# A change to a kernel

A Trainium2 kernel in Tile. Each change is traced through the code before it is run; then its result is given, and at the end why.

## The inputs

From the reference program:

~~~python
D_MODEL = 2048
BATCH = 1
SEQ = 256
DEPTH = 1
N_META = 16
POOL_WIDTH = D_MODEL // 2
POOL_WINDOWS = (2, 4, 8, 16)
N_POOL_GROUPS = len(POOL_WINDOWS)
POOL_GROUP_DIM = POOL_WIDTH // N_POOL_GROUPS
CONV_WIDTH = D_MODEL // 2
CONV_KERNEL = 31
D_FF = 4 * D_MODEL
IN_COLS = POOL_WIDTH + 2 * CONV_WIDTH + 2 * D_MODEL
RMS_EPS = 1e-6
LN_EPS = 1e-5
kernel_name = "hybrid_pool_conformer_gated_block"
_drawn_inputs = setup_inputs
def setup_inputs(seed: int = 0) -> dict:
    key = jax.random.key(seed)
    ks = jax.random.split(key, 24)
    f32 = jnp.float32
    n = lambda k, shape, s: jax.random.normal(k, shape, f32) * s
    gain = lambda k, shape: 1.0 + 0.05 * jax.random.normal(k, shape, f32)
    return {
        "x": jax.random.normal(ks[0], (BATCH, SEQ, D_MODEL), f32),
        "meta": n(ks[1], (N_META, D_MODEL), 1.0),
        "g_pre_mix": gain(ks[2], (DEPTH, D_MODEL)),
        "w_in": n(ks[3], (DEPTH, D_MODEL, IN_COLS), D_MODEL ** -0.5),
        "w_pool_grp": n(ks[4], (DEPTH, N_POOL_GROUPS, POOL_GROUP_DIM, POOL_GROUP_DIM), POOL_GROUP_DIM ** -0.5),
        "pool_scale": gain(ks[5], (DEPTH, POOL_WIDTH)),
        "w_pool_out": n(ks[6], (DEPTH, POOL_WIDTH, D_MODEL), POOL_WIDTH ** -0.5),
        "w_dw": n(ks[7], (DEPTH, CONV_KERNEL, CONV_WIDTH), CONV_KERNEL ** -0.5),
        "b_dw": n(ks[8], (DEPTH, CONV_WIDTH), 0.02),
        "conv_ln_g": gain(ks[9], (DEPTH, CONV_WIDTH)),
        "conv_ln_b": n(ks[10], (DEPTH, CONV_WIDTH), 0.02),
        "w_conv_out": n(ks[11], (DEPTH, CONV_WIDTH, D_MODEL), CONV_WIDTH ** -0.5),
        "w_o": n(ks[12], (DEPTH, D_MODEL, D_MODEL), D_MODEL ** -0.5),
        "g_post_mix": gain(ks[13], (DEPTH, D_MODEL)),
        "g_pre_mlp": gain(ks[14], (DEPTH, D_MODEL)),
        "w_up": n(ks[15], (DEPTH, D_MODEL, D_FF), D_MODEL ** -0.5),
        "w_down": n(ks[16], (DEPTH, D_FF, D_MODEL), D_FF ** -0.5),
        "g_post_mlp": gain(ks[17], (DEPTH, D_MODEL)),
    }
def setup_inputs(seed=0):
    import zlib
    import numpy as np
    out = dict(_drawn_inputs(seed))
    spreads = {}
    factors = {'b_dw': 3.682, 'conv_ln_b': 6.905}
    for name, (base, spread) in spreads.items():
        noise = np.random.default_rng([zlib.crc32(name.encode()), seed]).standard_normal(out[name].shape)
        drawn = base * np.exp(spread * noise) if base else spread * noise
        out[name] = __import__('jax').numpy.asarray(drawn.astype(out[name].dtype))
    for name, factor in factors.items():
        out[name] = (out[name] * factor).astype(out[name].dtype)
    return out
~~~

## The kernel

This version passes the check below. Parts that the changes do not touch are left out, as marked.

~~~python
from contextlib import ExitStack
import concourse.bass as bass
import concourse.tile as tile
from concourse import mybir
from concourse.masks import make_identity
from concourse._compat import with_exitstack
F32 = mybir.dt.float32
F32R = mybir.dt.float32r
AF = mybir.ActivationFunctionType
ALU = mybir.AluOpType
PSUM = bass.MemoryType.PSUM
P = 128
CK = 4
CW = 512
RMS_EPS = 1e-6
LN_EPS = 1e-5
class Plan:
# ... lines 18 to 23 left out
    def add(self, engine, cost, f, reads=(), writes=(), late=0.0):
        i = len(self.work)
        before = set()
        for b in reads:
            if b in self.writer:
                before.add(self.writer[b])
        for b in writes:
            before.update(self.readers.get(b, ()))
            if b in self.writer:
                before.add(self.writer[b])
        for b in reads:
            self.readers.setdefault(b, []).append(i)
        for b in writes:
            self.writer[b] = i
            self.readers[b] = []
        before.discard(i)
        self.work.append((engine, cost, f, sorted(before), late))
    def order(self):
        n = len(self.work)
        after = [[] for _ in range(n)]
        for i, (_, _, _, before, _) in enumerate(self.work):
# ... lines 45 to 47 left out
        for i, (engine, cost, _, _, _) in enumerate(self.work):
# ... lines 49 to 51 left out
        for i in reversed(range(n)):
            _, cost, _, _, late = self.work[i]
# ... lines 54 to 62 left out
        for _ in range(n):
# ... lines 64 to 72 left out
            e, cost, _, _, late = self.work[best]
# ... lines 74 to 80 left out
        return sorted(range(n), key=lambda i: (start[i], i))
    def emit(self):
        for i in self.order():
            self.work[i][2]()
@with_exitstack
def hybrid_block(ctx: ExitStack, tc: tile.TileContext, ins: dict, out: bass.AP):
# ... lines 87 to 89 left out
    T, D = x.shape
    M = meta.shape[0]
    L = M + T
    NT = T // P
    KD = D // P
    w_in = ins["w_in"][0]
    w_grp = ins["w_pool_grp"][0]
    NG, GD, _ = w_grp.shape
    w_pool_out = ins["w_pool_out"][0]
    w_conv_out = ins["w_conv_out"][0]
    w_o = ins["w_o"][0]
# ... lines 101 to 103 left out
    TAPS, CC = w_dw.shape
# ... lines 105 to 110 left out
    const = ctx.enter_context(tc.tile_pool(name="const", bufs=1))
    big = ctx.enter_context(tc.tile_pool(name="big", bufs=1))
    raws = ctx.enter_context(tc.tile_pool(name="raws", bufs=3))
    parts = ctx.enter_context(tc.tile_pool(name="parts", bufs=1))
    tmp = ctx.enter_context(tc.tile_pool(name="tmp", bufs=2))
    psA = ctx.enter_context(tc.tile_pool(name="psA", bufs=6, space=PSUM))
    psB = ctx.enter_context(tc.tile_pool(name="psB", bufs=2, space=PSUM))
    def f32(ap):
        return ap.bitcast(F32)
    def acc_tile(name):
        return psA.tile([P, CW], F32, tag="acc", name=name)
    def misc_tile(name):
        return psB.tile([P, CW], F32, tag="misc", name=name)
    ctx.enter_context(tc.manual_schedule())
    pending = []
    late = []
# ... lines 127 to 129 left out
    def flush(n=0):
        while len(late) > n:
            late.pop(0)()
    def drain(us=None):
        credit["us"] += us or 0.0
        while pending and (us is None or credit["us"] >= pending[0][0]):
            cost, f = pending[0]
            if f is late and late:
                if us is not None:
                    break
                flush()
            pending.pop(0)
# ... lines 142 to 148 left out
    def columns(w, k0, nk, c0, shape=(CK, CW)):
        ck, cw = shape
        return [(w[(k0 + kc) * P:(k0 + kc + ck) * P, c0:c0 + cw]
                 .rearrange("(k p) c -> p k c", p=P), shape) for kc in range(0, nk, ck)]
    NB = D // CW
    G0 = PW + 2 * CC
    HALF = (2 * CK, CW // 2)
    HALF_CW = CW // 2
    stream = []
    for h in range(CC // HALF_CW):
        for c0 in (PW, PW + CC):
            stream += columns(w_in, 0, KD, c0 + h * HALF_CW, HALF)
    for h in range(PW // HALF_CW):
        stream += columns(w_in, 0, KD, h * HALF_CW, HALF)
    standing_chunks = set()
    for n in range(2 * D // CW):
        stream += columns(w_in, 0, KD, G0 + n * CW)
    stream.append((w_grp.rearrange("g (k p) c -> p (g k) c", p=P), (NG * GD // P, GD)))
# ... lines 167 to 175 stand in the diff
    stream += columns(w_up, 0, KD, 0)
# ... lines 177 to 195 stand in the diff
        n = at["n"]
# ... lines 197 to 208 stand in the diff
        for n_, queue in first if n < FIRST else ((rows, nc.sync),):
            sl = slice(i, i + n_)
            queue.dma_start(raw[:, sl, :], src[:, sl, :])
            i += n_
        def high(sl):
            nc.scalar.copy(hi[:, sl, :], raw[:, sl, :])
        def low(sl):
            nc.vector.tensor_sub(lo[:, sl, :], raw[:, sl, :], f32(hi[:, sl, :]))
        def piece(i):
            def f():
                sl = slice(i * k, (i + 1) * k)
# ... lines 220 to 229 stand in the diff
    def fetch(ahead=2):
        for c in range(ahead + 1):
            if c == len(opened) and at["n"] < len(stream):
                open_chunk()
            if c < len(opened):
                split_pieces(c)
        flush()
        return opened.pop(0)[:2]
    ident = const.tile([P, P], F32, name="ident")
    make_identity(nc, ident)
    ones = const.tile([P, P], F32, name="ones")
    nc.gpsimd.memset(ones, 1.0)
    warm = const.tile([P, 1], F32, name="warm")
    def warm_up(func):
        nc.scalar.activation(warm, ones[:, 0:1], func)
    const.tile([P, 3 * LINE], F32, name="shift")
    x_in = big.tile([P, NT, D], F32, tag="k8", bufs=2, name="x_in")
    m_in = big.tile([M, D], F32, tag="a", name="m_in")
    xv = x.rearrange("(t p) d -> p t d", p=P)
    XB = D // CW
    cols, n_cols = {}, 0
    for name in ("g_pre_mix", "pool_scale", "b_dw", "conv_ln_g", "conv_ln_b", "g_pre_mlp"):
        cols[name] = n_cols
        n_cols += ins[name].shape[1] // P
    vecs = const.tile([P, n_cols], F32, name="vecs")
    def load_rows(queue, *names):
        rows = tmp.tile([48, P], F32, tag="g", name=f"rows_{names[0]}")
# ... lines 257 to 283 left out
    ssq = const.tile([P, NT + 1, XB], F32, name="ssq")
# ... lines 285 to 288 left out
        for _ in range(n):
# ... lines 290 to 292 left out
    def meta_tokens():
        pt = acc_tile("xm")[:, :KD * M].rearrange("p (k m) -> p k m", k=KD)
# ... lines 295 to 304 left out
    def x_tile(k):
        pt = acc_tile(f"xt_{k}")[:, :T]
# ... lines 307 to 313 left out
    def sq_tile(b, t):
        sl = slice(b * CW, (b + 1) * CW)
        junk = tmp.tile([P, CW], F32, tag="junk", bufs=1, name=f"sqx_{b}_{t}")
        src, n = (x_in[:, t, sl], P) if t < NT else (m_in[:, sl], M)
# ... lines 318 to 328 left out
        nc.vector.reduce_sum(tot, ssq, axis=mybir.AxisListType.X)
# ... lines 330 to 343 left out
        for t, lo_, n in [(NT, 0, M)] + [(t, M + t * P, P) for t in range(NT)]:
# ... lines 345 to 352 left out
    def mm2_high(acc, hi, act, k, cs, start, ts=slice(0, T), stop=False):
        off = act.shape[3] - T
        nc.tensor.matmul(acc.rearrange("p (a t) -> p a t", a=2)[:, :, ts], hi[:, k[0], cs],
                         act[:, k[1], :, off + ts.start:off + ts.stop], start=start, stop=stop,
                         skip_group_check=True)
    def mm2_low(acc, lo, act, k, cs, stop=False):
# ... lines 359 to 362 left out
        mm2_high(acc, hi, act, k, cs, first, stop=last)
        mm2_low(acc, lo, act, k, cs, stop=last)
    def acc_tiles(name, n=CW // P):
        return [acc_tile(f"acc_{name}_{j}") for j in range(n)]
    def project(act, nk, evac, name, mm=mm2, width=CW, shape=HALF, fill=0.0):
        ck, cw = shape
        accs = [acc[:, :width] for acc in acc_tiles(name, cw // P)]
        for kc in range(nk // ck):
# ... lines 371 to 386 left out
    def split(dst, k, src):
        def f():
            nc.scalar.copy(dst[:, k, 0, :], src)
            nc.vector.tensor_sub(dst[:, k, 1, :], src, f32(dst[:, k, 0, :]))
        late.append(f)
# ... lines 392 to 399 left out
            def f():
                c = conv["c"][:, q, :]
                nc.vector.scalar_tensor_tensor(c, conv["a"][:, q, i:i + T], taps[:, q, i:i + 1],
                                               c, op0=ALU.mult, op1=ALU.add)
# ... lines 404 to 410 left out
        def f(j, acc):
            q = j0 + j
            g = tmp.tile([P, L], F32, tag="g", name=f"g_{q}")
            nc.vector.tensor_mul(g, acc[:, :L], rb)
            def gated():
                nc.scalar.activation(g, g, AF.Sigmoid)
                nc.vector.tensor_mul(conv["a"][:, q, PAD:], gv.pop(0), g)
                pending.extend(conv_tile(q))
            late.append(gated)
# ... lines 420 to 428 left out
    accs = [acc[:, :L] for acc in acc_tiles("v0", HALF_CW // P)]
# ... lines 430 to 439 left out
        for j, acc in enumerate(accs):
# ... lines 441 to 448 left out
        for j, acc in enumerate(accs):
            evac_v(j, acc)
    def tap_columns():
        rows_to_columns(*other_rows)
        pt = misc_tile("taps_t")
# ... lines 454 to 465 left out
    items = [square_item(s_) for s_ in squares]
# ... lines 467 to 472 left out
    z = big.tile([P, KP, L], F32, tag="s1", name="z")
    GK = GD // P
    def evac_z(j0):
        def f(j, acc):
            nc.vector.tensor_mul(z[:, j0 + j, :], acc[:, :L], rb)
# ... lines 478 to 484 left out
    def pool_items(g):
        w = 1 << g
        src = level(g - 1)[:, GK:, :] if g else z
        dst = level(g)
        lo_ = 2 * w - 1
        q0 = g * GK
        box = {}
        def add(q):
            def f():
                nc.vector.tensor_add(dst[:, q:q + GK, lo_:], src[:, q:q + GK, lo_:],
                                     src[:, q:q + GK, lo_ - w:L - w])
            return f
        def diff():
            box["dm"] = dm = tmp.tile([P, GK, T], F32, tag="junk", bufs=1, name=f"dm_{g}")
# ... lines 499 to 502 left out
        def low():
            nc.vector.tensor_sub(d[:, q0:q0 + GK, 1, :], box["dm"], f32(d[:, q0:q0 + GK, 0, :]))
# ... lines 505 to 524 left out
    QW = 4
# ... lines 526 to 528 left out
        def f():
            c = conv["c"][:, q:q + QW, :]
            nc.vector.tensor_sub(c, c, wide(ln["mean"]))
            late.append(lambda: nc.scalar.activation(ln["sq"][:, q:q + QW, :], c, AF.Square))
        return f
    def ln_root():
# ... lines 535 to 541 left out
        late.append(root)
# ... lines 543 to 547 left out
    pending += [(0.2, ln_root), FETCH, (1.8, ln_newton)]
    def block_t(acc, hi, lo, act, kc, nk, t, ks=range(CK)):
        ts_ = slice(t * P, (t + 1) * P)
        for k in ks:
            kk = kc * CK + k
            for n, (a_, w_) in enumerate(((0, hi), (0, lo), (1, hi))):
                nc.tensor.matmul(acc, act(kk)[:, a_, ts_], w_[:, k, :],
                                 start=kk == 0 and n == 0, stop=kk == nk - 1 and n == 2)
    after = []
    def project_t(act, nk, evac, name, fill=0.0):
        accs = acc_tiles(name, NT)
        for kc in range(nk // CK):
            hi, lo = fetch()
            for t, acc in enumerate(accs):
                block_t(acc, hi, lo, act, kc, nk, t)
                if kc == nk // CK - 1:
                    evac(t, acc)
                if fill:
# ... lines 566 to 581 stand in the diff
    def u_of(k):
        return u[:, k, :, M:]
    def evac_gate(b, n):
        def f(t, acc):
            late.append(lambda: nc.scalar.activation(sg[b][:, t, block(n)], acc, AF.Sigmoid,
                                                     scale=sc["r"][:, t:t + 1]))
        return f
    for b in range(2):
        sg[b] = big.tile([P, NT, D], F32, tag=f"s{b}", name=f"sg{b}")
        for n in range(NB):
            project_t(u_of, KD, evac_gate(b, n), f"gate{b}{n}", fill=2.5)
    y = big.tile([P, KP, 2, T], F32R, tag="k8", bufs=2, name="y")
    hi, lo = fetch()
    for g in range(NG):
        for j in range(GK):
            q = g * GK + j
            acc = (acc_tile if q < KP - 2 else misc_tile)(f"acc_grp_{q}")[:, :T]
            for k in range(GK):
                mm3(acc, hi, lo, d, (g * GK + k, g * GK + k), slice(j * P, (j + 1) * P),
                    k == 0, k == GK - 1)
            nc.scalar.activation(y[:, q, 0, :], acc, AF.Copy, scale=col("pool_scale", q))
            nc.vector.scalar_tensor_tensor(y[:, q, 1, :], acc, col("pool_scale", q),
                                           f32(y[:, q, 0, :]), op0=ALU.mult, op1=ALU.subtract)
    drain(2.0)
    def ln_out():
        ln["out"] = big.tile([P, KC, 2, T], F32R, tag="k8", bufs=2, name="s_act")
    def ln_items(q0):
        c = conv["c"][:, q0:q0 + QW, :]
        sig = ln["sq"][:, q0:q0 + QW, :]
        def normed():
            nc.vector.tensor_mul(c, c, wide(ln["r"]))
            def affine():
                for q in range(q0, q0 + QW):
                    g_b = dict(scale=col("conv_ln_g", q), bias=col("conv_ln_b", q))
# ... lines 616 to 618 left out
            late.append(affine)
        def swish():
            nc.vector.tensor_mul(c, c, sig)
            late.append(lambda: nc.scalar.copy(ln["out"][:, q0:q0 + QW, 0, :], c))
        def low():
            nc.vector.tensor_sub(ln["out"][:, q0:q0 + QW, 1, :], c,
                                 f32(ln["out"][:, q0:q0 + QW, 0, :]))
        return [(1.1, f) for f in (normed, swish, low)]
    def ln_act():
        a_, b_ = ln_items(0), ln_items(QW)
        pending[0:0] = [a_[0], b_[0], FETCH, a_[1], b_[1], FETCH, a_[2], b_[2]]
    pending += [(0, ln_out), (0, ln_act)]
    def evac_pool(n):
        def f(t, acc):
            nc.vector.tensor_mul(sg[0][:, t, block(n)], acc, sg[0][:, t, block(n)])
        return f
    def y_of(k):
        return y[:, k, :, :]
    for n in range(NB):
        project_t(y_of, KP, evac_pool(n), f"po{n}", fill=2.4)
    drain()
# ... lines 640 to 675 stand in the diff
            self.v, self.q, self.r = (const.tile([P, NT, 1], F32, name=f"{n}_{name}")
                                      for n in "vqr")
        def start(self, t):
            nc.vector.reduce_sum(self.v[:, t], self.ssq[:, t, :NB - 1], axis=mybir.AxisListType.X)
            nc.vector.tensor_scalar(self.v[:, t], self.v[:, t], 1.0 / D, RMS_EPS,
                                    op0=ALU.mult, op1=ALU.add)
        def steps(self, t, last=None):
            v, q, r = self.v[:, t], self.q[:, t], self.r[:, t]
            def root():
                nc.vector.scalar_tensor_tensor(v, self.ssq[:, t, NB - 1:] if last is None else last,
                                               1.0 / D, v, op0=ALU.mult, op1=ALU.add)
                nc.scalar.activation(q, v, AF.Sqrt)
            def newton1():
                nc.vector.reciprocal(r, q)
                nc.vector.scalar_tensor_tensor(q, r, v, r, op0=ALU.mult, op1=ALU.mult)
            def newton2():
                nc.vector.tensor_scalar(q, q, -0.5, 1.5, op0=ALU.mult, op1=ALU.add)
                nc.vector.tensor_mul(r, r, q)
            return root, newton1, newton2
        def finish(self, t):
            for f in self.steps(t):
                f()
    norm1 = Norm("mix")
    norm3 = Norm("mlp")
    def square_of(src, norm, t, n, scale=1.0):
# ... lines 701 to 722 stand in the diff
        for i in range(nk):
            for t in range(n):
                nc.tensor.transpose(pt[:, i, t * P:(t + 1) * P],
                                    h1[:, t0 + t, (k0 + i) * P:(k0 + i + 1) * P], ident)
        sl = slice(t0 * P, (t0 + n) * P)
        def high():
            for i in range(nk):
                nc.scalar.activation(u2[:, k0 + i, 0, sl], pt[:, i, :], AF.Copy,
                                     scale=col("g_pre_mlp", k0 + i))
        def low(i):
            nc.vector.scalar_tensor_tensor(
                u2[:, k0 + i, 1, sl], pt[:, i, :], col("g_pre_mlp", k0 + i),
# ... lines 735 to 748 stand in the diff
    norm1.finish(0)
    for n in range(2):
        residual(0, n)
    last_block(0)
    def both(parts):
        high, low = parts
# ... lines 755 to 764 stand in the diff
    chain[0]()
    high()
    residual(0, 2)
    for i, f in enumerate(chain[1:]):
        f()
        low(i)
    for i in range(len(chain) - 1, CK):
# ... lines 772 to 779 stand in the diff
                kk = kc * CK + k
                mm2_high(acc, ups[kc][0], u2, (k, kk), slice(j * P, (j + 1) * P),
                         t == 0 and kk == 0, slice(t * P, (t + 1) * P))
    def up_low(kc):
        for k in range(CK):
            for j, acc in enumerate(accs):
                mm2_low(acc, ups[kc][1], u2, (k, kc * CK + k), slice(j * P, (j + 1) * P))
    up_high(0, 0)
    both(u2_tiles(0, 1, 2 * CK, CK))
    up_high(1, 0)
    parts_ = u2_tiles(1, 1, 0, CK)
    residual(1, 1)
    both(parts_)
    up_high(2, 0)
    both(u2_tiles(1, 1, CK, CK))
    residual(1, 2)
# ... lines 796 to 802 stand in the diff
    up_high(1, 1)
    up_low(1)
    open_chunk()
    split_pieces(0)
    for k0 in (3 * CK, 3 * CK + 2):
        high, low = u2_tiles(0, NT, k0, 2)
        high()
        low(0)
        low(1)
    up_high(2, 1)
    up_low(2)
    hi, lo = fetch()
    flush()
    A1, A2, S3, S1 = range(4)
    S2, S4 = 2, 3
    KH = PF // (2 * P)
    forms = []
    for b in range(2):
        room = big.tile([P, b * LINE + KD * T], F32R, tag=f"s{b}", name=f"forms_{b}")
        forms.append(room[:, b * LINE:].rearrange("p (f k a t) -> p f k a t", f=4, k=KH, a=2))
    F_raw = big.tile([P, 2 * NT * D // 2], F32, tag="k8", bufs=2, name="F_raw")
    F = F_raw[:, :NT * D // 2].rearrange("p (t n c) -> p t n c", t=NT, n=2)
    Q = F_raw[:, NT * D // 2:].rearrange("p (f k t) -> p f k t", f=4, k=KH)
    S3Q, S1Q, S4Q, SQ = range(4)
    S2Q = S3Q
    room_of = {}
    for b, tag in enumerate("ac"):
        room_of[b] = big.tile([P, CK * CW], F32, tag=tag, name=f"raw_{tag}")
    for b in range(3):
        room_of[2 + b] = raws.tile([P, CK * CW], F32, tag="raw", name=f"raw_m{b}")
# ... lines 833 to 838 left out
    plan = Plan()
    FIRST_PIECE = "U1a0 U1a1 U1b0 R U1b1 P1 X1 X3"
    PIECE = "U1a0 U1a1 P1 X1 U1b0 U1b1 X3"
    NEXT = "U0a0+ P5 X2 P6 X4 P7 U0a1+ P3 U0b0+ P2 U0b1+ P4"
    LAST_PIECE = "U1a0 U1a1 Y1 U1b0 U1b1 X1 Y3 Y2 Y4 X2 X3 X4"
    steps = []
    for i in range(NP):
        text = (FIRST_PIECE + " " + NEXT if i == 0 else
                PIECE + " " + NEXT if i < NP - 1 else LAST_PIECE)
        steps += [(s[:-1], i + 1) if s[-1] == "+" else (s, i) for s in text.split()]
    products = [s for s in steps if s[0] != "R"]
# ... lines 850 to 856 left out
    def source(what, i):
        if what[0] == "U":
            h, pr, c = int(what[1]), "ab".index(what[2]), int(what[3])
            return columns(w_up, c * HALF[0], HALF[0], i * PF + h * CW + pr * HALF_CW, HALF)[0]
        h, n = AT[what]
        return columns(w_down, (i * 2 + h) * KH, KH, n * CW)[0]
    def raw_of(s, i):
        return (RAW_OF.get(s, s), i)
    uses = []
    for m_, (s, i) in enumerate(products):
        if m_ >= len(opened):
            if s in SUM_FOR:
                uses.append((m_, "sum", [(r, i) for r in SUM_FOR[s]]))
            uses.append((m_, "split", [raw_of(s, i)]))
    last_use = {}
    to_load = []
    for n, (_, _, raws_) in enumerate(uses):
        for r in raws_:
            if r not in last_use:
                to_load.append(r)
            last_use[r] = n
    free_rooms = list(room_of)
    room_at = {}
    def load(r):
        src, (rows, width) = source(*r)
        room = room_at[r] = free_rooms.pop(0)
        plan.add("SP", 3.2, lambda: nc.sync.dma_start(
            room_of[room].rearrange("p (k c) -> p k c", k=rows), src),
            writes=(f"raw{room}",), late=2.0)
    def loads():
# ... lines 887 to 894 stand in the diff
            done = len(last_use_order) - len(uses)
            _, what, raws_ = uses.pop(0)
            rooms = [room_at[r] for r in raws_]
            names = [f"raw{r}" for r in rooms]
            if what == "sum":
                a_, b_ = (room_of[r][:, :CK * CW] for r in rooms)
                plan.add("DVE", 2.29, lambda: nc.vector.tensor_add(a_, a_, b_),
                         reads=names, writes=names[:1])
            else:
# ... lines 904 to 918 stand in the diff
                plan.add("DVE", 2.29, low, reads=names + [f"hi{q}"], writes=(f"lo{q}",))
            for r in raws_:
                if last_use[r] == done:
                    free_rooms.append(room_at[r])
            loads()
    last_use_order = list(uses)
    ssq2 = const.tile([P, NT, NB], F32, name="ssq2")
    r2 = const.tile([P, NT], F32, name="r2")
    box2 = {}
    def square_h1(t, n):
        return lambda: square_of(h1[:, t, block(n)], ssq2, t, n)
    def mean2():
        box2["v"] = v = tmp.tile([P, NT], F32, tag="tot", name="tot2")
        nc.vector.reduce_sum(v, ssq2, axis=mybir.AxisListType.X)
        nc.vector.tensor_scalar(v, v, 1.0 / D, RMS_EPS, op0=ALU.mult, op1=ALU.add)
    def root2():
        box2["q"] = tmp.tile([P, NT], F32, tag="rs", bufs=1, name="rs_q_2")
        nc.scalar.activation(box2["q"], box2["v"], AF.Sqrt)
    def diag2():
        rsqrt(r2, box2["q"], box2["v"])
        box2["diag"] = []
        for t in range(NT):
            dg = tmp.tile([P, P], F32, tag="g", name=f"diag2_{t}")
            nc.vector.tensor_scalar_mul(dg, ident, r2[:, t:t + 1])
            box2["diag"].append(dg)
    def rows2():
        for t in range(NT):
            nc.tensor.matmul(banks["b"][:, t * P:(t + 1) * P], ones, box2["diag"][t],
                             start=True, stop=True)
    def up_pair(h, pr, i, accs, acc_names, s_name, s_tile):
        box = {}
        def half(j):
            def f():
                box[j] = tmp.tile([P, T], F32, tag="v", bufs=5, name=f"half_{h}{pr}{j}_{i}")
                nc.scalar.copy(box[j], accs[j][:, :T])
            return f
        def total(j):
            def f():
                if j == 0:
                    box["s"] = s_tile().rearrange("p (j t) -> p j t", j=2)
                nc.vector.tensor_add(box["s"][:, j, :], box[j], accs[j][:, T:])
# ... lines 960 to 963 left out
        rest = (h, pr, i, s_name, box)
# ... lines 965 to 969 left out
    def relu_squared(h, pr, i, s_name, box):
        ks = slice(2 * pr, 2 * pr + 2)
# ... lines 972 to 979 left out
        def a_(f):
# ... lines 981 to 983 left out
        A = f"A{h}{pr}"
        plan.add("ACT", 0.75, square, reads=(s_name,), writes=(s_name,))
        if i < NP - 1 and h == 0:
            plan.add("ACT", 0.42, lambda: nc.scalar.copy(q_(S1Q), a_(A2)),
                     reads=(s_name,), writes=(f"q1{pr}",))
            plan.add("DVE", 0.42, lambda: nc.vector.tensor_sub(q_(S3Q), a_(A1), a_(A2)),
                     reads=(s_name,), writes=(f"q3{pr}",))
        elif i < NP - 1:
            plan.add("DVE", 0.42, lambda: nc.vector.tensor_sub(q_(S1Q), q_(S1Q), a_(A2)),
                     reads=(s_name, f"q1{pr}"), writes=(f"q1{pr}",))
            plan.add("DVE", 0.42, lambda: nc.vector.scalar_tensor_tensor(
                q_(S2Q), q_(S3Q), -1.0, a_(A2), op0=ALU.mult, op1=ALU.subtract),
                reads=(s_name, f"q3{pr}"), writes=(f"q3{pr}",))
            plan.add("DVE", 0.42, lambda: nc.vector.tensor_add(q_(S4Q), a_(A1), q_(S2Q)),
                     reads=(s_name, f"q3{pr}"), writes=(f"q4{pr}",))
        def dst(part):
            return G[:, A1:A2 + 1, ks, part, :]
        def src():
            return box["s"].rearrange("p j (f t) -> p f j t", f=2)
        plan.add("ACT", 0.68, lambda: nc.scalar.copy(dst(0), src()), reads=(s_name,), writes=(A,))
        plan.add("DVE", 0.70, lambda: nc.vector.tensor_sub(dst(1), src(), f32(dst(0))),
                 reads=(s_name, A), writes=(A + "l",))
# ... lines 1006 to 1013 left out
    def split_form(b, f, name, q, q_name):
        G = forms[b]
        src = [f"{q_name}{pr}" for pr in range(2)]
        plan.add("ACT", 0.68, lambda: nc.scalar.copy(G[:, f, :, 0, :], Q[:, q]),
                 reads=src, writes=(name,))
        plan.add("DVE", 0.70, lambda: nc.vector.tensor_sub(
            G[:, f, :, 1, :], Q[:, q], f32(G[:, f, :, 0, :])),
            reads=src + [name], writes=(name + "l",))
# ... lines 1022 to 1033 left out
    def down(acc, box, h, f, start, stop, cs=slice(0, CW)):
# ... lines 1035 to 1041 left out
    BANK = {"P1": "a", "P6": "a", "P7": "a", "P4": "a", "P5": "b", "P3": "b", "P2": "b"}
    OPENS = ("P1", "P5", "P2")
    GIVES = {"P1": (0, 0, 1, True), "P2": (0, 0, 1, False), "P3": (0, 1, 1, False),
# ... lines 1045 to 1047 left out
        t, n, sign, first_ = GIVES[s]
        bank, dst, name = banks[BANK[s]], F[:, t, n, :], f"F{2 * t + n}"
        def f():
            if i == 0 and first_:
                nc.vector.tensor_scalar_mul(dst, bank, float(sign))
            else:
                (nc.vector.tensor_add if sign > 0 else nc.vector.tensor_sub)(dst, dst, bank)
# ... lines 1055 to 1059 left out
        h, pr, c = int(s[1]), "ab".index(s[2]), int(s[3])
        pair = [banks["u0"], banks["u1"]]
        for j in range(2):
            def f(j=j):
                for k in range(HALF[0]):
                    kk = c * HALF[0] + k
                    mm2(pair[j], split_at[m_]["hi"], split_at[m_]["lo"], u2, (k, kk),
                        slice(j * P, (j + 1) * P), kk == 0, kk == KD - 1)
# ... lines 1068 to 1088 left out
            plan.add("DVE", 0.69, lambda t=t, name=name: nc.vector.tensor_add(
                F[:, t, n, :], F[:, t, n, :], banks[name]), reads=(name, blk), writes=(blk,))
# ... lines 1091 to 1096 left out
        def f():
            for k in range(CK):
                kk = 3 * CK + k
                cs = slice(j * P, (j + 1) * P)
                if kk < KD - 1:
                    mm2(accs[j], hi, lo, u2, (k, kk), cs, False, False)
                else:
                    mm2_low(accs[j], lo, u2, (k, kk), cs)
                    mm2_high(accs[j], hi, u2, (k, kk), cs, False, stop=True)
# ... lines 1106 to 1117 left out
    for pr in range(2):
        up_done(0, pr, 0, accs[2 * pr:2 * pr + 2], [f"x{pr}{j}" for j in range(2)])
    m_ = 0
# ... lines 1121 to 1124 left out
            plan.add("DVE", 0.4, lambda: nc.vector.tensor_copy(rb[:, :T], banks["b"][:, :T]),
                     reads=("b",), writes=("rb",))
# ... lines 1127 to 1143 left out
        half_, room = c0 // (D // 2), (F, Fx)
# ... lines 1145 to 1147 left out
        src, name = tokens_of(t, n)
# ... lines 1149 to 1151 left out
        src, name = tokens_of(t, n)
        plan.add("DVE", 0.69, lambda: nc.vector.tensor_mul(
            dst_of(t, n * CW, (n + 1) * CW), src, g_mlp[:, block(n)]),
            reads=(name, f"raw{room_g}"), writes=(f"out{t}{n}", name if n < 2 else f"raw{room_f}"))
# ... lines 1156 to 1164 left out
    plan.add("DVE", 0.69, lambda: nc.vector.tensor_copy(Fx[:, 1, 1, :], banks["x11"]),
             reads=("x11",), writes=("rest", f"raw{room_f}"))
# ... lines 1167 to 1169 left out
            def f(dst=dst, c0=c0, c1=c1, queue=(nc.sync, nc.scalar)[n % 2]):
                nc.vector.scalar_tensor_tensor(dst, dst, norm3.r[:, t], h1[:, t, c0:c1],
                                               op0=ALU.mult, op1=ALU.add)
                queue.dma_start(ov[:, t, c0:c1], dst)
# ... lines 1174 to 1200 left out
            nc.vector.tensor_add(s_, Fx[:, 1, 1, cs], banks["ab"[e]][:, cs])
            junk = tmp.tile([P, CW], F32, tag="junk", bufs=1, name=f"sq_last_{e}")
# ... lines 1203 to 1235 left out
~~~

## The check

Each version is built for the chip and then run in the instruction-level simulator with its race detector on. The run must end, and the outputs must be finite and agree with the reference within bounds. A version can fail by a data race, a semaphore race, a deadlock, NaN or inf, wrong values, a read of memory that it has not written, or a refusal by the build. The simulator fills memory that was never written with NaN and refuses most reads of bytes that still belong to an earlier tile. Tile gives a tile its slot at its first write; tiles of one tag take their slots in the order in which the code first writes them, while other ready work may be reordered; a deadlock over slots is found when the kernel is built.

## Change 1, to the kernel above

~~~diff
--- before.py
+++ after.py
@@ -167,9 +167,8 @@
     for w, nk in ((w_pool_out, KP), (w_conv_out, KC)):
         for n in range(NB):
             stream += columns(w, 0, nk, n * CW)
-    for n in range(NB):
-        stream += columns(w_o, 0, KD, n * CW)
-    spare = {len(stream) + 1: "s0", len(stream) + 2: "s1"}
+    stream += columns(w_o, 0, 2 * CK, 0)[::-1]
+    UP0 = len(stream)
     PF = 2 * CW
     NP = FF // PF
     standing_chunks.update(range(len(stream), len(stream) + NB + 2))
@@ -177,19 +176,18 @@
     stream += columns(w_up, 0, KD, CW, HALF)
     FIRST = KD // HALF[0]
     opened = []
-    at = {"n": 0}
+    at = {"n": 0, "parts": 0}
     LINE = 16
-    PLACES = {n: (2, 1) for n in standing_chunks}
     KEYS = [f"{tag}{b}" for tag in ("lo", "hi") for b in range(3)]
     ready = {}
     def part_room(key, name):
         return parts.tile([P, CK * CW + 3 * LINE], F32R, tag=key, name=name)
     for key in KEYS:
         ready[key] = part_room(key, f"{key[:2]}_{key[2]}")
-    def part_tile(tag, n):
+    def part_tile(tag, n, standing=False):
         key = f"{tag}{n % 3}"
         room = ready.pop(key) if key in ready else part_room(key, f"{tag}_{n}")
-        place = PLACES.get(n, (1, 1))[("hi", "lo").index(tag)]
+        place = 2 if standing and tag == "hi" else 1
         shift = (place - 1 - 3 * KEYS.index(key)) % 4 * LINE
         return room[:, shift:shift + CK * CW]
     def open_chunk(first=((2, nc.sync),) * 4):
@@ -197,12 +195,9 @@
         at["n"] += 1
         src, (rows, width) = stream[n]
         raw = raws.tile([P, CK * CW], F32, tag="raw", name=f"raw_{n}")
-        if n in spare:
-            both = big.tile([P, 2, CK * CW], F32R, tag=spare[n], name=f"parts_{n}")
-            hi, lo = both[:, 0, :], both[:, 1, :]
-        else:
-            hi, lo = part_tile("hi", n), part_tile("lo", n)
-        raw, hi, lo = (t.rearrange("p (k c) -> p k c", k=rows) for t in (raw, hi, lo))
+        hi, lo = (part_tile(tag, at["parts"], n in standing_chunks) for tag in ("hi", "lo"))
+        at["parts"] += 1
+        flat, (raw, hi, lo) = raw, (t.rearrange("p (k c) -> p k c", k=rows) for t in (raw, hi, lo))
         pieces = rows if n < FIRST + 1 else 1
         k = rows // pieces
         i = 0
@@ -220,10 +215,7 @@
                 high(sl)
                 low(sl)
             return f
-        todo = [piece(i) for i in range(pieces)]
-        if n in spare:
-            todo = [lambda: high(slice(0, rows)), lambda: low(slice(0, rows))]
-        opened.append((hi, lo, todo))
+        opened.append((hi, lo, [piece(i) for i in range(pieces)], flat))
     def split_pieces(c):
         while opened[c][2]:
             opened[c][2].pop(0)()
@@ -566,16 +558,6 @@
                     drain(fill / NT)
             while after:
                 after.pop(0)()
-    def project_t_but_two(act, nk, accs):
-        n = nk // CK
-        for kc in range(n - 2):
-            hi, lo = fetch()
-            for t, acc in enumerate(accs):
-                block_t(acc, hi, lo, act, kc, nk, t)
-        return [fetch(1), fetch(0)]
-    def project_t_two(act, nk, accs, two, t):
-        for i, (hi, lo) in enumerate(two):
-            block_t(accs[t], hi, lo, act, nk // CK - 2 + i, nk, t)
     sg = [None, None]
     def block(n):
         return slice(n * CW, (n + 1) * CW)
@@ -640,36 +622,48 @@
     warm_up(AF.Sqrt)
     m = big.tile([P, LINE + KD * 2 * T], F32R, tag="um", name="m")[:, LINE:].rearrange(
         "p (k a t) -> p k a t", k=KD, a=2)
-    def to_features(n, t, mt):
-        def f():
-            pt = misc_tile(f"mt_{n}_{t}").rearrange("p (k c) -> p k c", k=CK)
+    def feature_steps(n, t, mt):
+        box = {}
+        def turn():
+            box["pt"] = pt = misc_tile(f"mt_{n}_{t}").rearrange("p (k c) -> p k c", k=CK)
             for i in range(CK):
                 nc.tensor.transpose(pt[:, i, :], mt[:, i * P:(i + 1) * P], ident)
-            dst = m[:, n * CK:(n + 1) * CK, :, t * P:(t + 1) * P]
-            nc.scalar.copy(dst[:, :, 0, :], pt)
-            nc.vector.tensor_sub(dst[:, :, 1, :], pt, f32(dst[:, :, 0, :]))
-        return f
+        dst = m[:, n * CK:(n + 1) * CK, :, t * P:(t + 1) * P]
+        def high():
+            nc.scalar.copy(dst[:, :, 0, :], box["pt"])
+        def low():
+            nc.vector.tensor_sub(dst[:, :, 1, :], box["pt"], f32(dst[:, :, 0, :]))
+            if n < 2:
+                nc.scalar.copy(A[:, t, n], box["pt"])
+        return turn, high, low
+    def mt_of(n, t):
+        return mts[:, (n * NT + t) % (CC // CW * 2), :]
     def evac_conv(n):
         def f(t, acc):
-            mt = mts[:, (n * NT + t) % (CC // CW * 2), :]
+            mt = mt_of(n, t)
             nc.vector.tensor_mul(mt, acc, sg[1][:, t, block(n)])
             nc.vector.tensor_add(mt, mt, sg[0][:, t, block(n)])
-            blocks.append(to_features(n, t, mt))
+            blocks.extend(feature_steps(n, t, mt))
         return f
     def s_act_of(k):
         return ln["out"][:, k, :, :]
+    A = big.tile([P, NT, 2, CK, P], F32, tag="a", name="A")
+    def sums_of_m():
+        a11, a12, a21, a22 = (A[:, t, h] for t in range(2) for h in range(2))
+        nc.vector.tensor_sub(a11, a11, a21)
+        nc.vector.tensor_sub(a21, a21, a22)
+        nc.vector.scalar_tensor_tensor(a22, a11, -1.0, a22, op0=ALU.mult, op1=ALU.subtract)
+        nc.vector.tensor_add(a12, a12, a22)
     mts = big.tile([P, CC // CW * 2, CW], F32, tag="c", name="mts")
     blocks = []
     for n in range(NB):
-        after += blocks
+        after += blocks + [sums_of_m] * (n == 2)
         blocks.clear()
         project_t(s_act_of, KC, evac_conv(n), f"co{n}")
-    after += blocks
     h1 = big.tile([P, NT, D], F32, tag="k8", bufs=2, name="h1")
     nc.gpsimd.dma_start(h1, xv)
-    g_mix = big.tile([P, D], F32, tag="a", name="g_mix")
-    nc.gpsimd.dma_start(g_mix, ins["g_post_mix"].broadcast_to([P, D]))
     og = big.tile([P, NT, D], F32, tag="k8", bufs=2, name="og")
+    later = {}
     class Norm:
         def __init__(self, name):
             self.ssq = const.tile([P, NT, NB], F32, name=f"ssq_{name}")
@@ -701,22 +695,250 @@
         junk = tmp.tile([P, CW], F32, tag="junk", bufs=1, name=f"sq_{norm}_{n}_{t}")
         nc.scalar.activation(junk, src, AF.Square, scale=scale, accum_out=norm[:, t, n:n + 1])
     def last_factor(dst, acc, n):
-        nc.vector.tensor_mul(dst, acc, g_mix[:, block(n)])
-    def evac_o(n):
-        def f(t, acc):
-            square_of(acc, norm1.ssq, t, n)
-            last_factor(og[:, t, block(n)], acc, n)
-            if n == NB - 2:
-                norm1.start(t)
-        return f
+        nc.vector.tensor_mul(dst, acc, later["g_mix"][:, block(n)])
     def residual(t, n):
         nc.vector.scalar_tensor_tensor(
             h1[:, t, block(n)], og[:, t, block(n)], norm1.r[:, t], h1[:, t, block(n)],
             op0=ALU.mult, op1=ALU.add)
     def m_of(k):
         return m[:, k, :, :]
-    for n in range(NB - 1):
-        project_t(m_of, KD, evac_o(n), f"o{n}")
+    plan = Plan()
+    HALVES = ("hi", "lo")
+    SA1, SA2, SA3, SA4 = ((1, 0), (1, 1), (0, 0), (0, 1))
+    B_OF = {"P1": (0, 0), "P2": (1, 0), "P3": (1, 1), "P5": (0, 0), "P6": (0, 0), "P4": (0, 0),
+            "P7": (1, 1)}
+    A_OF = {"P1": (0, 0), "P2": (0, 1), "P4": (1, 1)}
+    FORM_OF = {"P3": SA4, "P5": SA1, "P6": SA2, "P7": SA3}
+    INTO = {"P1": "a", "P2": "c00", "P3": "c01", "P5": "b", "P6": "a", "P4": "c10", "P7": "a"}
+    GIVES_O = {"P1": [(0, 0, 1)], "P6": [(0, 1, -1)], "P7": [(1, 0, 1), (1, 1, -1)],
+               "P5": [(0, 1, 1), (1, 1, 1)]}
+    PAIRS = ("P2 P1 X02 P3 P5 X12 P6 P4 X03 P7 X13", "P2 P1 P3 X02 P5 P6 P4 X03 P7 X12 X13")
+    WAITS = {(0, "P1", 0): "X02", (0, "P5", 0): "X12", (0, "P5", 1): "X12", (0, "P7", 1): "X13",
+             (1, "P1", 0): "X02"}
+    flush()
+    assert at["n"] == UP0 and len(opened) == 2
+    room_of = {b: opened[b][3] for b in range(2)}
+    room_of[2] = raws.tile([P, CK * CW], F32, tag="raw", name="raw_o2")
+    wide_room = big.tile([P, 2, CK * CW], F32, tag="s1", name="raw_o")
+    for b in range(2):
+        room_of[3 + b] = wide_room[:, b, :]
+    Sf = big.tile([P, NT, 2, CK, 2, P], F32R, tag="s0", name="forms_o")
+    free_rooms = [2, 3, 4]
+    room_at = {("B", 0, 1, 0): 0, ("B", 0, 0, 0): 1}
+    steps = [(pr, s) for pr, text in enumerate(PAIRS) for s in text.split()]
+    def raw_key(pr, s):
+        if s[0] == "P":
+            return ("B", pr) + B_OF[s]
+        return ("X", pr, int(s[2]), int(s[1]))
+    def source_o(key):
+        _, pr, kb, n = key
+        return columns(w_o, kb * CK, CK, (2 * pr + n) * CW)[0][0]
+    def room_view(room):
+        return room_of[room][:, :CK * CW].rearrange("p (k c) -> p k c", k=CK)
+    last_use, wanted = {}, []
+    for i, (pr, s) in enumerate(steps):
+        key = raw_key(pr, s)
+        last_use[key] = i
+        if s == "P4":
+            last_use[("B", pr, 1, 0)] = i
+        if key not in wanted and key not in room_at:
+            wanted.append(key)
+    wanted += [("U", n) for n in range(3)]
+    def loads_o():
+        while wanted and free_rooms:
+            key = wanted[0]
+            if key[0] == "U":
+                free_rooms.sort()
+                if free_rooms[0] > 2:
+                    return
+                src, (rows, _) = stream[UP0 + key[1]]
+            else:
+                src, rows = source_o(key), CK
+            wanted.pop(0)
+            room = room_at[key] = free_rooms.pop(0)
+            plan.add("SP", 3.2, lambda room=room, src=src, rows=rows: nc.sync.dma_start(
+                room_of[room][:, :CK * CW].rearrange("p (k c) -> p k c", k=rows), src),
+                writes=(f"raw{room}",), late=2.0)
+    def add_second(room, pr, kb):
+        src = source_o(("B", pr, kb, 1))
+        plan.add("POOL", 1.0, lambda: nc.gpsimd.dma_start(room_view(room), src, accum_op=ALU.add),
+                 reads=(f"raw{room}",), writes=(f"raw{room}",), late=9.0)
+    banks_o = {}
+    boxes = {}
+    first_p = at["parts"] - 2
+    for i in range(2):
+        boxes[i] = dict(zip(HALVES, opened[i][:2]))
+    opened.clear()
+    def split_room(i, room, rows=CK, up=False):
+        box, n, q = boxes.setdefault(i, {}), first_p + i, (first_p + i) % 3
+        raw = room_of[room][:, :CK * CW]
+        def high():
+            box["flat"] = part_tile("hi", n, up)
+            nc.scalar.copy(box["flat"], raw)
+            box["hi"] = box["flat"].rearrange("p (k c) -> p k c", k=rows)
+        def low():
+            lo = part_tile("lo", n, up)
+            nc.vector.tensor_sub(lo, raw, f32(box["flat"]))
+            box["lo"] = lo.rearrange("p (k c) -> p k c", k=rows)
+        plan.add("ACT", 1.91, high, reads=(f"raw{room}",), writes=(f"hi{q}",))
+        plan.add("DVE", 2.29, low, reads=(f"raw{room}", f"hi{q}"), writes=(f"lo{q}",))
+    def add_rooms(to, room):
+        a_, b_ = room_of[to][:, :CK * CW], room_of[room][:, :CK * CW]
+        plan.add("DVE", 2.29, lambda: nc.vector.tensor_add(a_, a_, b_),
+                 reads=(f"raw{to}", f"raw{room}"), writes=(f"raw{to}",))
+    def weights_o(i):
+        pr, s = steps[i]
+        key = raw_key(pr, s)
+        room = room_at[key]
+        if s == "P6":
+            other = room_at[("B", pr, 1, 1)]
+            add_rooms(room, other)
+            add_second(other, pr, 0)
+        if s == "P4":
+            add_rooms(room, room_at[("B", pr, 1, 0)])
+        if i >= 2:
+            split_room(i, room)
+        if s == "P1":
+            add_second(room, pr, 0)
+        for k_, last in last_use.items():
+            if last == i:
+                free_rooms.append(room_at[k_])
+        loads_o()
+    def forms_o(f):
+        dst, src, name = Sf[:, f[0], f[1]], A[:, f[0], f[1]], f"S{f[0]}{f[1]}"
+        plan.add("ACT", 0.68, lambda: nc.scalar.copy(dst[:, :, 0, :], src), reads=("A",),
+                 writes=(name,))
+        plan.add("DVE", 0.70, lambda: nc.vector.tensor_sub(dst[:, :, 1, :], src,
+                                                           f32(dst[:, :, 0, :])),
+                 reads=("A", name), writes=(name,))
+    def multiply(acc, box, form, start, stop, ks=range(CK)):
+        for k in ks:
+            for n, (a_, w_) in enumerate(((0, "hi"), (0, "lo"), (1, "hi"))):
+                nc.tensor.matmul(acc, form(k, a_), box[w_][:, k, :],
+                                 start=start and k == 0 and n == 0, stop=stop and k == CK - 1 and n == 2, skip_group_check=True)
+    def m_block(t, kb):
+        return lambda k, a_: m[:, kb * CK + k, a_, t * P:(t + 1) * P]
+    begun = set()
+    def product_o(i):
+        pr, s = steps[i]
+        q = (first_p + i) % 3
+        parts_ = [f"hi{q}", f"lo{q}"]
+        if s[0] == "X":
+            n, kb = int(s[1]), int(s[2])
+            for t in range(NT):
+                if t and pr and n:
+                    continue
+                bank = f"c{t}{n}"
+                start = (pr, bank) not in begun
+                begun.add((pr, bank))
+                plan.add("PE", 2.72, lambda t=t, start=start, bank=bank: multiply(
+                    banks_o[bank], boxes[i], m_block(t, kb), start, kb == 3),
+                    reads=parts_ + [f"m{kb}{t}"], writes=(f"{bank}",))
+            return
+        bank = INTO[s]
+        start = s in ("P1", "P5") or bank[0] == "c" and (pr, bank) not in begun
+        if bank[0] == "c":
+            begun.add((pr, bank))
+        if s in A_OF:
+            form, names = m_block(*A_OF[s]), []
+        else:
+            f = FORM_OF[s]
+            form, names = (lambda k, a_: Sf[:, f[0], f[1], k, a_, :]), [f"S{f[0]}{f[1]}"]
+        plan.add("PE", 2.72, lambda: multiply(banks_o[bank], boxes[i], form, start, True),
+                 reads=parts_ + names, writes=(bank,))
+        if s in GIVES_O:
+            give_o(pr, s, bank)
+    waiting = {}
+    def give_o(pr, s, bank):
+        j = "ab".index(bank)
+        st = og[:, j, block(NB - 1)]
+        plan.add("ACT", 0.62, lambda: nc.scalar.copy(st, banks_o[bank]), reads=(bank,),
+                 writes=(f"st{j}",))
+        for e, (t, n, sign) in enumerate(GIVES_O[s]):
+            if (pr, s, e) in WAITS:
+                waiting.setdefault((pr, WAITS[pr, s, e]), []).append((t, n, sign, j, st))
+            else:
+                add_o(pr, t, n, sign, j, st)
+    def add_o(pr, t, n, sign, j, st):
+        name = f"c{t}{n}"
+        new = (pr, name) not in begun
+        begun.add((pr, name))
+        def f():
+            dst = banks_o[name]
+            if new:
+                nc.vector.tensor_scalar_mul(dst, st, float(sign))
+            else:
+                (nc.vector.tensor_add if sign > 0 else nc.vector.tensor_sub)(dst, dst, st)
+        plan.add("DVE", 0.69, f, reads=(f"st{j}",), writes=(name,))
+    def new_banks(pr, order):
+        for name in order:
+            def f(name=name):
+                banks_o[name] = acc_tile(f"o{pr}_{name}")
+            plan.add("PE", 0.0, f, writes=(name,))
+    def m_last(t):
+        f_pe, f_hi, f_lo = feature_steps(NB - 1, t, mt_of(NB - 1, t))
+        plan.add("PE", 0.45, f_pe, writes=(f"mt{t}",))
+        plan.add("ACT", 0.62, f_hi, reads=(f"mt{t}",), writes=(f"m3{t}",))
+        plan.add("DVE", 0.69, f_lo, reads=(f"mt{t}", f"m3{t}"), writes=(f"m3{t}",))
+    def load_g_mix():
+        later["g_mix"] = g = big.tile([P, D], F32, tag="a", name="g_mix")
+        nc.gpsimd.dma_start(g, ins["g_post_mix"].broadcast_to([P, D]))
+    def evac_o(n, t, bank):
+        plan.add("ACT", 0.92, lambda: square_of(banks_o[bank], norm1.ssq, t, n), reads=(bank,),
+                 writes=("junk", f"ssq{t}"))
+        plan.add("DVE", 0.69, lambda: last_factor(og[:, t, block(n)], banks_o[bank], n),
+                 reads=(bank, "g_mix"), writes=(f"og{t}{n}",))
+    new_banks(0, ("c00", "c10", "c01", "c11", "a", "b"))
+    loads_o()
+    for f in (SA4, SA1, SA2, SA3):
+        forms_o(f)
+    plan.add("POOL", 1.0, load_g_mix, writes=("A", "g_mix"), late=3.0)
+    for i in range(2):
+        weights_o(i)
+    for i, (pr, s) in enumerate(steps):
+        for w in range(max(i, 2), min(i + 3, len(steps))):
+            if w not in boxes:
+                weights_o(w)
+        if (pr, s) == (1, "P1"):
+            new_banks(1, ("c00", "c10", "c01", "c11"))
+        product_o(i)
+        for rest in waiting.pop((pr, s), ()):
+            add_o(pr, *rest)
+        if i < NT:
+            m_last(i)
+        if pr == 0 and s == "X13":
+            for n in range(2):
+                for t in range(NT):
+                    evac_o(n, t, f"c{t}{n}")
+        if pr == 1 and s == "P7":
+            for t in range(NT):
+                evac_o(2, t, f"c{t}0")
+                plan.add("DVE", 0.4, lambda t=t: norm1.start(t), reads=(f"ssq{t}",),
+                         writes=(f"v{t}",))
+    split_room(len(steps), room_at["U", 0], CK, True)
+    at["parts"] = first_p + len(steps) + 1
+    at["n"] += 3
+    early = {}
+    def split_early(n, tag, gone):
+        raw = room_of[room_at["U", n]][:, :CK * CW]
+        def high():
+            early[n] = both = big.tile([P, 2, CK * CW], F32R, tag=tag, name=f"parts_up{n}")
+            nc.scalar.copy(both[:, 0, :], raw)
+        def low():
+            nc.vector.tensor_sub(early[n][:, 1, :], raw, f32(early[n][:, 0, :]))
+        name = f"raw{room_at['U', n]}"
+        plan.add("ACT", 1.91, high, reads=(name,), writes=[f"early{n}"] + gone)
+        if n == 2:
+            return low
+        plan.add("DVE", 2.29, low, reads=(name, f"early{n}"), writes=(f"early{n}",))
+    split_early(1, "s0", [f"S{t}{h}" for t in range(2) for h in range(2)])
+    late_low = split_early(2, "s1", ["raw3", "raw4"])
+    plan.emit()
+    last_o = [banks_o["c01"], banks_o["c11"]]
+    two = [boxes[len(steps) - 2], boxes[len(steps) - 1]]
+    ups = [(boxes[len(steps)]["hi"], boxes[len(steps)]["lo"])]
+    ups += [tuple(early[n][:, e, :].rearrange("p (k c) -> p k c", k=CK) for e in range(2))
+            for n in (1, 2)]
     u2 = m
     def u2_tiles(t0, n, k0, nk):
         pt = misc_tile(f"ht_{t0}_{k0}").rearrange("p (k c) -> p k c", k=nk)
@@ -735,14 +957,6 @@
                 f32(u2[:, k0 + i, 0, sl]), op0=ALU.mult, op1=ALU.subtract)
         return high, low
     assert NT == 2 and NB == 4 and CK == 4
-    last_o = acc_tiles("o_last", NT)
-    two = project_t_but_two(m_of, KD, last_o)
-    while len(opened) < 3:
-        open_chunk()
-    split_pieces(1)
-    split_pieces(0)
-    opened[2][2].pop(0)()
-    project_t_two(m_of, KD, last_o, two, 0)
     def last_block(t):
         last_factor(og[:, t, block(NB - 1)], last_o[t], NB - 1)
     square_of(last_o[0], norm1.ssq, 0, NB - 1)
@@ -755,10 +969,10 @@
         high()
         for i in range(CK):
             low(i)
-    block_t(last_o[1], *two[0], m_of, NB - 2, KD, 1)
-    block_t(last_o[1], *two[1], m_of, NB - 1, KD, 1, (0, 1))
+    multiply(last_o[1], two[0], m_block(1, 2), False, False)
+    multiply(last_o[1], two[1], m_block(1, 3), False, False, (0, 1))
     both(u2_tiles(0, 1, 0, CK))
-    block_t(last_o[1], *two[1], m_of, NB - 1, KD, 1, (2, 3))
+    multiply(last_o[1], two[1], m_block(1, 3), False, True, (2, 3))
     square_of(last_o[1], norm1.ssq, 1, NB - 1)
     high, low = u2_tiles(0, 1, CK, CK)
     chain = norm1.steps(1)
@@ -772,8 +986,6 @@
         low(i)
     residual(1, 0)
     accs = acc_tiles("up00")
-    ups = list(opened)
-    opened.clear()
     def up_high(kc, t):
         for k in range(CK):
             for j, acc in enumerate(accs):
@@ -796,7 +1008,7 @@
     last_block(1)
     residual(1, 3)
     residual(0, 3)
-    ups[2][2].pop(0)()
+    late_low()
     up_high(0, 1)
     up_low(0)
     both(u2_tiles(1, 1, 2 * CK, CK))
@@ -887,8 +1099,8 @@
         while to_load and free_rooms:
             load(to_load.pop(0))
     split_at = {}
-    first_n = at["n"] - len(opened)
-    for m_, (hi_, lo_, _) in enumerate(opened):
+    first_n = at["parts"] - len(opened)
+    for m_, (hi_, lo_, _, _) in enumerate(opened):
         split_at[m_] = {"hi": hi_, "lo": lo_}
     def weights(m_):
         while uses and uses[0][0] <= m_:
@@ -904,15 +1116,14 @@
                 box = split_at[m_] = {}
                 raw = room_of[rooms[0]][:, :CK * CW]
                 n, q = first_n + m_, (first_n + m_) % 3
-                if products[m_][0][0] == "U":
-                    PLACES[n] = (2, 1)
-                rows, width = HALF if products[m_][0][0] == "U" else (CK, CW)
+                up = products[m_][0][0] == "U"
+                rows = HALF[0] if up else CK
                 def high():
-                    box["flat"] = part_tile("hi", n)
+                    box["flat"] = part_tile("hi", n, up)
                     nc.scalar.copy(box["flat"], raw)
                     box["hi"] = box["flat"].rearrange("p (k c) -> p k c", k=rows)
                 def low():
-                    lo = part_tile("lo", n)
+                    lo = part_tile("lo", n, up)
                     nc.vector.tensor_sub(lo, raw, f32(box["flat"]))
                     box["lo"] = lo.rearrange("p (k c) -> p k c", k=rows)
                 plan.add("ACT", 1.91, high, reads=names, writes=(f"hi{q}",))
~~~

### Trace

1. Hunks in order.
 - Stream: `w_o` shrinks to two chunks, kb 1 then kb 0. `spare` goes and `UP0` is added.
 - Parts: slots now go by `at["parts"]`, `PLACES` becomes `standing`, and `opened` entries gain `flat`.
 - `project_t_but_two` and `project_t_two` go.
 - `feature_steps` splits the transpose into three steps and copies blocks 0 and 1 into `A` (tag "a"). `sums_of_m` forms four sums in place.
 - `g_mix` loads later, inside the plan.
 - New plan for the o-projection: rooms 0 to 4 (three "raw" tiles, two halves of tag "s1"), `Sf` (tag "s0"), banks c00, c10, c01, c11, a, b (tag "acc", 6 slots), staging in `og` block 3, accumulating DMAs, and early splits of up chunks 1 and 2.
 - Tail: `multiply` replaces `block_t` for the last two chunks, and `late_low` replaces a pop.
 - Last hunks: `first_n` and `split_at` follow `at["parts"]`.

2. Algebra. `sums_of_m` leaves A11-A21 at (0,0), A21-A22 at (1,0), A21-A22-A11 at (1,1) and A12+A21-A11-A22 at (0,1). The weights become B11+B12 (P5), +B22 (P6), +B21 (P4), and B22+B12 (P7). c01 = P3-(P1+P6)+P5 reduces to A11B12+A12B22. c10 = P4+(P1+P6+P7) reduces to A21B11+A22B21. c11 = P5-(P1+P6+P7) reduces to A21B12+A22B22. The signs in `GIVES_O` are right.

3. Do the four sums see finished blocks? At n == 2, `after += blocks + [sums_of_m] * (n == 2)` queues the six steps of n = 1 first. The queue is popped from the front and emptied by the end of `project_t`. `A` is complete when it is summed.

4. Sizes. `A` is 2·2·4·128·4 = 8192 bytes, equal to `g_mix` on the same tag. `Sf` is 4096 elements, 16 KiB, equal to `sg0`. `raw_o` is 16 KiB, equal to `sg1`. No tag grows.

5. Rooms. Steps 0 to 10 are P2 P1 X02 P3 P5 X12 P6 P4 X03 P7 X13; steps 11 to 21 are P2 P1 P3 X02 P5 P6 P4 X03 P7 X12 X13. First loads: X02→2, B(1,1)→3, X12→4. w2 frees 2 for X03, w5 frees 4 for X13, and w7 frees 0 and 1 for pair 1's B(1,0) and B(0,0). w8 gives 2 to B(1,1), w9 gives 3 to X02, w10 gives 4 to X03, and w14 gives 3 to X12. w17 gives 0 to X13 and 1 to U0, w19 gives 2 to U1, and w21 gives 0 to U2. Every `room_at[key]` exists before it is read.

6. Could an accumulating DMA overtake the split it must follow? `add_second` reads and writes `raw{room}`. For pair 1 it is planned after `split_room`, and for pair 0 the splits precede the plan. Its next reader (P5's split) reads the same name. The Trainium skill (DMA bandwidth page) allows accumulate only from the GpSimd queue, and this one is issued there.

7. Parts. Weights i+3 are planned at iteration i+1, after product i read `hi{q}` and `lo{q}`. U0 takes index first_p+22, and `at["parts"] = first_p + len(steps) + 1` makes the next open use +23. Slots rotate cleanly.

8. Staging. `st0` is written at steps 1, 6, 9, 12, 16 and 19. Its deferred reads fall after steps 2, 10 and 14, each before the next write. `st1` is written at 4 and 15, with deferred reads after 5. Nothing is overwritten early.

9. Banks, pair 0. `new_banks(0, ...)` runs before all products. c00: P2 starts it, then X02, `add_o` of P1, X03. c10: X02 starts it, then P4, X03, P7's add. c01: P3 starts it. c11: X12 starts it. Matmuls onto DVE sums need set bits. The Trainium skill's PSUM page states that VectorE writes leave the bits alone and that a matmul without `first_mm` adds where they are set. They were set by a 512-column start, so these add.

10. Banks, pair 1. Where does the swap to new tiles sit against the first product? The loop says `if (pr, s) == (1, "P1"): new_banks(1, ("c00", "c10", "c01", "c11"))`. `PAIRS[1]` begins "P2 P1", so step 11 is (1, "P2") and the swap is planned only at step 12. At step 11 `INTO["P2"]` is c00, `start` is true because (1,"c00") is not in `begun`, and the pair is then added.

11. Could the plan still put the swap first? P2 is added with `writes=(bank,)`, bank "c00". The swap task for c00 is added later, also with `writes=(name,)`. `before.add(self.writer[b])` makes the swap depend on P2. `banks_o[bank]` is looked up when the lambda runs, so P2 goes to the old tile o0_c00 (after its evacuation), and then `banks_o["c00"]` becomes o1_c00. The order is fixed on every schedule.

12. What touches o1_c00 first? Step 13, P3, writes c01. Step 14, X02 with t = 0, n = 0, computes `start = (pr, bank) not in begun`, which is False for c00. So the first access of o1_c00 is a matmul with start False. P1's add to c00 is held by `WAITS` until after this X02, so no DVE write precedes it. All six acc slots were covered by earlier 512-column matmuls, so their bits are set, and the matmul adds onto bytes that o1_c00 never wrote. Those bytes belong to an earlier tile in whichever slot it gets.

13. Could reuse of o0_c00's slot rescue the numbers? It would leave P2's product physically in place, but the bytes would still be another tile's, and the accumulation reads them. In any other slot P2's product is lost and stale outputs enter block 2 of the projection.

14. The other pair-1 banks. c01's first writer is P3 at step 13 with start True, after the swap. c10's is X02 with start True. c11's is P5's `tensor_scalar_mul`, which writes all 512 columns. Its later start-False matmuls add to owned bytes with bits still set. Only c00 is broken.

15. Tail. `last_o` uses c01 and c11, both from the new tiles. X12 and X13 for t = 1 are skipped in pair 1 and done by the `multiply` calls. `early[1]` waits on all S names, `early[2]` on raw3 and raw4. `late_low` runs before `open_chunk` reuses room 0. No fault there.

16. Weighing. The one certain fault is pair 1's late bank swap: P2 fills the retired tile, and X02 accumulates into a fresh tile nobody wrote. The read of stale bytes is met at that matmul, before any output comparison. Wrong values in columns 1024 to 1535 of the projection would be the second form, if accumulation were not counted as a read. The forecast is a refused read of another tile's data.

Verdict before the run: it reads memory that it has not written, or goes out of bounds (chance of passing: 4 in 100).

### Result

The version read memory that it had not written, or went out of bounds.

~~~text
RuntimeError: Attempt to read data for psum tensor o1_c00_4023 (id: 103) accessed memory that's potentially conflicting with
  - o0_c00_3720 (line 121, id: 95)
~~~

## Trying a fix

Steps 10 to 12 of the trace found this: `o1_c00` is the tile the message says is read, at the matmul with `start` False, and `o0_c00`, the earlier tile it conflicts with, is the one P2 filled. The swap has to be planned before pair 1's first product, P2.

~~~diff
--- before.py
+++ after.py
@@ -900,5 +900,5 @@
             if w not in boxes:
                 weights_o(w)
-        if (pr, s) == (1, "P1"):
+        if (pr, s) == (1, "P2"):
             new_banks(1, ("c00", "c10", "c01", "c11"))
         product_o(i)
~~~

The four swaps now follow pair 0's evacuations, planned at (0, "X13"), and precede P2, which opens `o1_c00` with `start` True; X02 then adds to it. Each new tile follows the last use of its namesake, so six slots suffice and a deadlock is unlikely. The other pair 1 banks keep their first writers. A second fault may be hidden in the accumulating DMAs or in `c11`, seeded by the Vector engine. A pass is likely. Chance of passing: 80 in 100.

The patched version passed the check.

The patch cures the fault: P2 now writes the tile that X02 adds to. It adds no needless order and gives up nothing; no other printed place needs mending. "precede P2" holds for all four swaps in planning order, but only the one for `c00` is tied to P2 by name. The pass shows neither feared second fault, in the accumulating DMAs or in `c11`; the patched version was not run on a chip.

## Why change 1 failed

The rule that decides is from the stated check and the message: most reads of bytes that belong to another tile are refused, as this one was, and a matmul without start reads what it adds to. Before the change, `project_t` called `acc_tiles` ahead of its first matmul and kept that list, so no name could change tiles inside a sum.

As for a chip, PSUM tiles are padded to one bank, so a conflict means the same bank. There P2's product lies intact with its bits set, and the Trainium skill's PSUM page says that such a matmul adds. X02 would therefore likely add to the right partial sum (not run), though the code would rely on that slot coincidence.

The trace in hindsight. Steps 10 to 12 decided it. Step 13 left the slot open; the message settles it, since the new tile overlaps the one that P2 had just filled. Step 16 is false in "Wrong values in columns 1024 to 1535 of the projection would be the second form": with that slot P2's 512 columns remain and X02 adds to them, so likely no wrong values follow. Recounting gives the same algebra, the same 22 steps, the room order, the staging writes at 1, 6, 9, 12, 16, 19 and at 4, 15, and the part indices. In step 6, "for pair 0 the splits precede the plan" holds only for the DMA planned at P1; the one planned at P6 follows P3's `split_room`, which is itself in the plan, and the shared `raw{room}` name still orders the two. The patched version's pass supports the closures of steps 2 to 9, 14 and 15 in the simulator.

To carry over. When a plan looks up a bank by name as each task runs and tracks first writes in a separate set, check that the new tile is planned before the first task that sets the mark, be it a product or an addition such as the one that opens `c11`, in every phase's order string.
